# A change to a kernel

A Trainium2 kernel in Tile. Each change is traced through the code before it is run; then its result is given, and at the end why.

## The inputs

From the reference program:

~~~python
D_MODEL = 1024
BATCH = 1
SEQ = 1024
DEPTH = 2
GRID_W = 64
CTX_LEN = 256
EPS = 1e-6
DN_H = 4
DN_DK = 128
DN_DV = 128
SHORT_CONV = 3
GLA_H = 4
GLA_DK = 64
GLA_DV = 128
GLA_RANK = 16
GLA_TAU = 16.0
CHUNK = 64
REC_SIZES = (DN_H * DN_DK, DN_H * DN_DK, DN_H * DN_DV, DN_H * DN_DV, 2 * DN_H, 2 * DN_H,
             GLA_H * GLA_DK, GLA_H * GLA_DK, GLA_H * GLA_DV, GLA_H * GLA_DV, 2 * GLA_RANK)
REC_IN = sum(REC_SIZES)
REC_MIX = DN_H * DN_DV + GLA_H * GLA_DV
ATT_H = 8
ATT_KVH = 2
ATT_G = ATT_H // ATT_KVH
ATT_HD = 128
ATT_QKV = (ATT_H + 2 * ATT_KVH) * ATT_HD
Q_BLOCK = 128
ROPE_THETA = 10000.0
ROPE_PAIRS = ATT_HD // 4
D_FF = 2816
FFN_CONV = 3
kernel_name = 'hybrid_deltanet_gla_gqa_dit'
_drawn_inputs = setup_inputs
def setup_inputs(seed: int = 0) -> dict:
    key = jax.random.key(seed)
    ks = iter(jax.random.split(key, 32))
    f32 = jnp.float32
    def nrm(shape, scale):
        return jax.random.normal(next(ks), shape, f32) * scale
    def gain(shape):
        return 1.0 + nrm(shape, 0.02)
    NE = (DEPTH + 1) // 2
    NO = DEPTH // 2
    dt = jnp.exp(jax.random.uniform(next(ks), (NE, 2, DN_H), f32, math.log(1e-3), math.log(1e-1)))
    return {
        'x': nrm((BATCH, SEQ, D_MODEL), 1.0),
        'c': nrm((BATCH, D_MODEL), 1.0),
        'ctx': nrm((BATCH, CTX_LEN, D_MODEL), 1.0),
        'c_ctx': nrm((D_MODEL,), 1.0),
        'mod_w': nrm((DEPTH, D_MODEL, 6 * D_MODEL), 0.5 * D_MODEL ** -0.5),
        'mod_b': nrm((DEPTH, 6 * D_MODEL), 0.02),
        'rec_w_in': nrm((NE, D_MODEL, REC_IN), D_MODEL ** -0.5),
        'rec_conv': nrm((NE, SHORT_CONV, 2 * DN_H * DN_DK + DN_H * DN_DV), 0.5),
        'dn_a_log': jnp.log(jax.random.uniform(next(ks), (NE, 2, DN_H), f32, 1.0, 16.0)),
        'dn_dt_bias': dt + jnp.log(-jnp.expm1(-dt)),
        'dn_norm': gain((NE, DN_DV)),
        'gla_w2': nrm((NE, 2, GLA_RANK, GLA_H * GLA_DK), GLA_RANK ** -0.5),
        'gla_b2': nrm((NE, 2, GLA_H * GLA_DK), 0.1),
        'gla_norm': gain((NE, GLA_DV)),
        'rec_w_out': nrm((NE, REC_MIX, D_MODEL), REC_MIX ** -0.5),
        'att_w_qkv': nrm((NO, D_MODEL, ATT_QKV), D_MODEL ** -0.5),
        'att_q_norm': gain((NO, ATT_HD)),
        'att_k_norm': gain((NO, ATT_HD)),
        'att_w_out': nrm((NO, ATT_H * ATT_HD, D_MODEL), (ATT_H * ATT_HD) ** -0.5),
        'ffn_w_up': nrm((DEPTH, D_MODEL, 2 * D_FF), D_MODEL ** -0.5),
        'ffn_conv': nrm((DEPTH, FFN_CONV, D_FF), 0.5),
        'ffn_w_down': nrm((DEPTH, D_FF, D_MODEL), D_FF ** -0.5),
        'final_norm': gain((D_MODEL,)),
    }
def setup_inputs(seed=0):
    import zlib
    import numpy as np
    out = dict(_drawn_inputs(seed))
    spreads = {}
    factors = {'ctx': 2.994,
     'c_ctx': 2.677,
     'dn_norm': 8.0,
     'gla_b2': 8.0,
     'gla_norm': 8.0,
     'att_q_norm': 8.0,
     'att_k_norm': 8.0,
     'final_norm': 2.826}
    for name, (base, spread) in spreads.items():
        noise = np.random.default_rng([zlib.crc32(name.encode()), seed]).standard_normal(out[name].shape)
        drawn = base * np.exp(spread * noise) if base else spread * noise
        out[name] = __import__('jax').numpy.asarray(drawn.astype(out[name].dtype))
    for name, factor in factors.items():
        out[name] = (out[name] * factor).astype(out[name].dtype)
    return out
~~~

## The kernel

This version passes the check below. Parts that the changes do not touch are left out, as marked.

~~~python
from contextlib import ExitStack
import numpy as np
import concourse.bass as bass
import concourse.tile as tile
from concourse import mybir
from concourse._compat import with_exitstack
F32 = mybir.dt.float32
F32R = mybir.dt.float32r
I32 = mybir.dt.int32
AF = mybir.ActivationFunctionType
ALU = mybir.AluOpType
PSUM = bass.MemoryType.PSUM
DRAM = bass.MemoryType.DRAM
AX = mybir.AxisListType
D = 1024
KD = 8
NCTX = 256
NLAT = 1024
NT = NCTX + NLAT
NB = NT // 128
CHUNKS = [(0, 256), (256, 512), (768, 512)]
# ... lines 22 to 24 left out
EPS = 1e-6
# ... lines 26 to 37 left out
        same = (j // (2 * s)) == (i // (2 * s))
# ... lines 39 to 41 left out
    same = (j // 64) == (i // 64)
# ... lines 43 to 65 left out
):
    nc = tc.nc
    V, S, G, T = nc.vector, nc.scalar, nc.gpsimd, nc.tensor
# ... lines 69 to 72 left out
    def dump(name, ap):
        if dbg is not None and name in dbg:
            dma(dbg[name], ap)
    def act(o, i, f, bias=0.0, scale=1.0):
        S.activation(out=o, in_=i, func=f, bias=bias, scale=scale)
    def tt(e, o, a, b, op):
        e.tensor_tensor(out=o, in0=a, in1=b, op=op)
    def ts(e, o, a, s1, s2, op0, op1=None):
        if op1 is None:
            e.tensor_scalar(out=o, in0=a, scalar1=s1, scalar2=None, op0=op0)
        else:
            e.tensor_scalar(out=o, in0=a, scalar1=s1, scalar2=s2, op0=op0, op1=op1)
    def stt(e, o, a, s, b, op0, op1):
        e.scalar_tensor_tensor(out=o, in0=a, scalar=s, in1=b, op0=op0, op1=op1)
    def pool(stack, name, bufs, psum=False, side=None):
        kw = {"space": PSUM} if psum else {}
        return stack.enter_context(tc.tile_pool(name=name, bufs=bufs, reuse_waits="tile", side=side, **kw))
    const = pool(ctx, "const", 1)
    dr = ctx.enter_context(tc.tile_pool(name="dr", bufs=1, space=DRAM))
    ident = const.tile([128, 128], F32, name="ident")
    dma(ident, consts[:, C_ID:C_ID + 128])
    ones = const.tile([128, 128], F32, name="ones")
    V.memset(ones, 1.0)
    epsc = const.tile([128, 1], F32, name="epsc")
    V.memset(epsc, EPS)
    onec = const.tile([128, 1], F32, name="onec")
    V.memset(onec, 1.0)
# ... lines 100 to 111 stand in the diff
    sh_scr = [dr.tile([NB, 128, 4, 128], F32, name=f"sh_scr{h}") for h in range(4)]
    dd_scr = [dr.tile([2, NB, 128, 2, 128], F32, name=f"dd_scr{h}") for h in range(4)]
    nd_scr = [dr.tile([2, NB, 4, 32, 32], F32, name=f"nd_scr{h}") for h in range(4)]
    xd_scr = [dr.tile([2, 2, NB, 128, 32], F32, name=f"xd_scr{h}") for h in range(4)]
# ... lines 116 to 127 left out
    def hilo(pl, shape, name):
        return [pl.tile(shape, F32R, tag=f"{name}{e}", name=f"{name}{e}") for e in "hl"]
    def mm3(ps, wh, wl, xh, xl, first, last):
        T.matmul(ps, lhsT=wh, rhs=xh, start=first, stop=False)
        T.matmul(ps, lhsT=wh, rhs=xl, start=False, stop=False)
        T.matmul(ps, lhsT=wl, rhs=xh, start=False, stop=last)
    def split(hi, lo, src, lo_eng=None):
        S.copy(out=hi, in_=src)
        tt(lo_eng or G, lo, src, hi.bitcast(F32), ALU.subtract)
    def normalised(tmp, psp, tag, xs):
        n = xs.shape[-1]
        nb = n // 128
        sq = tmp.tile([128, KD, n], F32, tag="rm_sq", name="rm_sq", bufs=5 if tmp.name.startswith("tmpe") else 2 if tmp.name.startswith("tmpq") else 2)
        act(sq, xs, AF.Square)
        rs = tmp.tile([128, n], F32, tag="rm_rs", name="rm_rs", bufs=2)
        V.tensor_reduce(out=rs, in_=sq.rearrange("p k t -> p t k"), axis=AX.X, op=ALU.add)
        ps = psp.tile([128, 512], F32, tag=tag, name="rm_ps")
        pv = ps[:, 0:n].rearrange("p (b m) -> p b m", m=128)
        for b in range(nb):
            T.matmul(pv[:, b], lhsT=rs[:, b * 128:(b + 1) * 128], rhs=ones, start=True, stop=True)
        cs = tmp.tile([128, 2, nb, 1], F32, tag="rm_cs", name="rm_cs", bufs=2)
        ts(V, cs[:, 0], pv[:, :, 0:1], 1.0 / D, EPS, ALU.mult, ALU.add)
        G.tensor_tensor(out=cs[:, 1], in0=cs[:, 0], in1=nhalf[:, :, None].to_broadcast([128, nb, 1]), op=ALU.pow)
        dg = tmp.tile([128, nb, 128], F32, tag="rm_dg", name="rm_dg", bufs=2)
        for b in range(nb):
# ... lines 153 to 175 stand in the diff
            if k < 4:
                act(o[:, k], t[:, k], AF.Copy if sh is None else AF.Identity, bias=b_, scale=s_)
            elif k < 6:
                ts(G, o[:, k], t[:, k], s_, 1.0 if sh is None else b_, ALU.mult, ALU.mult if sh is None else ALU.add)
            else:
                ts(V, o[:, k], t[:, k], s_, 1.0 if sh is None else b_, ALU.mult, ALU.mult if sh is None else ALU.add)
    def modulate(t, s1, sh, hi, lo):
        scale_shift(t, t, s1, sh)
        for k in (0, 4):
            S.copy(out=hi[:, k:k + 4], in_=t[:, k:k + 4])
# ... lines 186 to 203 stand in the diff
        for k in range(KD):
            w = pool.tile([128, width], F32, tag="mw", name="mw", bufs=bufs)
            (eng or nc.sync).dma_start(out=w, in_=mod_w[l, k * 128:(k + 1) * 128, c0:c0 + width])
            for d in conds:
                s_ = sc[:, d, k:k + 1]
                if k == 0:
                    ts(V, acc[d], w, s_, None, ALU.mult)
# ... lines 211 to 213 left out
        def fin():
            for d in conds:
                ps = psp.tile([128, 512], F32, tag=tag, name="mps")
                w_ = 128 if width < 512 else 1
                for m in range(nm):
                    T.matmul(ps[:, m * w_:m * w_ + w_], lhsT=acc[d][:, m * 128:(m + 1) * 128], rhs=ones[:, 0:w_],
# ... lines 220 to 224 left out
                if idx in (1, 4):
                    ts(V, m_, m_, 1.0, None, ALU.add)
                if idx == 5:
                    ts(V, m_, m_, 0.5, None, ALU.mult)
        if late is None:
            fin()
        else:
            late.append(fin)
    def mod_chain(specs):
        late = []
        for sp in specs:
            for i, _ in enumerate(mod_steps(*sp, late=late)):
                if i == 1 and len(late) > 0:
                    late.pop(0)()
                yield
        for fin in late:
            fin()
    def mod_acc(*a):
        for _ in mod_steps(*a):
            pass
    def mcol(l, d, idx):
        return modc[l][d][:, idx * 8:idx * 8 + 8]
    hA = ExitStack()
# ... lines 248 to 254 stand in the diff
    pr = pool(pa, "pr", 2, psum=True, side="right")
    pj = pool(pa, "pj", 2, psum=True, side="right")
    pm = pool(pa, "pm", 3, psum=True, side="right")
    pt = pool(pa, "pt", 1, psum=True, side="right")
    with ExitStack() as p0:
        ini = p0.enter_context(tc.tile_pool(name="ini", bufs=1, reuse_waits="tile"))
        ld = p0.enter_context(tc.tile_pool(name="ld", bufs=2, reuse_waits="tile"))
        tmp = p0.enter_context(tc.tile_pool(name="tmp0", bufs=1, reuse_waits="tile"))
# ... lines 263 to 269 left out
        def transposed(n_rows, first):
            pst = pt.tile([128, 512], F32, tag="pt", name="pst")
            for i in range(n_rows):
                T.transpose(pst[:, i * 128:(i + 1) * 128], rows[first + i], ident)
            return pst
        pst = transposed(1, 0)
        V.tensor_copy(out=modb, in_=pst[:, 16:112])
        th = ini.tile([128, 2, 16], F32, name="th0")
        act(th[:, 0], pst[:, 0:16], AF.Tanh, scale=0.5)
        V.tensor_copy(out=th[:, 1], in_=pst[:, 0:16])
        ts(V, th[:, 0], th[:, 0], 1.0, 0.5, ALU.add, ALU.mult)
# ... lines 281 to 297 left out
        for s_ in range(5):
# ... lines 299 to 301 left out
            s1, sh = mcol(0, d, 1), mcol(0, d, 0)
            xin = [ld.tile([128, D], F32, tag="xin", name="xin", bufs=10) for _ in range(2)]
            st = ini.tile([128, 6], F32, tag="st", name="st", bufs=2)
            sq = tmp.tile([128, D], F32, tag="sq", name="sq")
# ... lines 306 to 314 left out
            hi, lo = hhi[ci][:, :, o:o + 256], hlo[ci][:, :, o:o + 256]
# ... lines 316 to 332 left out
        V.tensor_copy(out=conv_r, in_=pst[:, 0:36])
        V.tensor_copy(out=conv_f[:, 0].rearrange("p a b -> p (a b)"), in_=pst[:, 36:102])
        V.tensor_copy(out=b2c, in_=pst[:, 112:116])
        ts(V, nrmc, pst[:, 104:106], 0.5, None, ALU.mult)
        V.tensor_copy(out=conv_f[:, 1].rearrange("p a b -> p (a b)"), in_=pst[:, 128:194])
# ... lines 338 to 343 left out
    def load_w(src, n, wst, wsp, ncol=None, kst=4):
        out_ = []
        for hf in range(2):
            hi = wsp.tile([128, 4, n], F32R, tag="whi", name="whi")
            lo = wsp.tile([128, 4, n], F32R, tag="wlo", name="wlo")
            for k0 in range(0, 4, kst):
                st = wst.tile([128, kst, n], F32, tag="wst", name="wst")
                r0 = (hf * 4 + k0) * 128
                if ncol is not None:
                    G.memset(st, 0.0)
                for dst, col, m in (ncol or ((0, src, n),)):
                    dma(st[:, :, dst:dst + m], W[r0:r0 + kst * 128, col:col + m].rearrange("(k p) m -> p k m", p=128))
                split(hi[:, k0:k0 + kst], lo[:, k0:k0 + kst], st)
            out_.append((hi, lo))
        return out_
    def projb(pj, w, sub, ci, n):
        ps = pj.tile([128, 512], F32, tag="pj", name="pj")
        for k in range(KD):
            hi, lo = w[k // 4]
# ... lines 363 to 367 left out
    def proja(pj, w, b):
        ci, o = blk_of(b)
        ps = pj.tile([128, 512], F32, tag="pj", name="pj")
        for k in range(KD):
            hi, lo = w[k // 4]
# ... lines 373 to 380 left out
    def dn_step(h, d, n):
        b = (FORD, BORD)[d][n]
        dh = d * 4 + h
# ... lines 384 to 386 left out
        sh = db.tile([128, 4, 128], F32, tag=f"sh{d}", name="sh")
# ... lines 388 to 400 left out
        else:
            r = sh[:, 3]
        p2 = pr.tile([128, 128], F32, tag="p", name="p2")
        T.matmul(p2, lhsT=dd[:, 1], rhs=r, start=True, stop=True)
# ... lines 405 to 410 left out
        if n < NB - 1:
            sn = ds.tile([128, 128], F32, tag="S", name="sn", bufs=4)
            if st is not None:
                stt(V, sn, st, eT[:, b, dh:dh + 1], p3[:, 1], ALU.mult, ALU.add)
            else:
                S.copy(out=sn, in_=p3[:, 1])
        if st is not None:
            if (h, b) in seen:
                tt(G, q_, q_, o[:, b], ALU.add)
# ... lines 420 to 428 left out
            dump(f"o{h}", o)
    pend = []
    def dn_run(cnt):
        for _ in range(min(cnt, len(pend))):
# ... lines 433 to 444 stand in the diff
            idx, q4 = pieces.pop(0)
            mod_acc(pl, psp, tag, 0, idx, (0, 1), q4, 256)
    def gate_p(h8, pl, tag):
        gi, j = divmod(h8, 4)
        w = load_w((1536, 3088)[gi] + j * 128, 128, wst, wsp)
        for ci, (t0, n) in enumerate(CHUNKS):
            ps = projb(pj, w, 0, ci, n)
            gt = pl.tile([128, 512], F32, tag=tag, name="gt")
            act(gt[:, 0:n], ps[:, 0:n], AF.Tanh, scale=0.5)
            stt(V, gt[:, 0:n], gt[:, 0:n], 1.0, ps[:, 0:n], ALU.add, ALU.mult)
            dma(gate_scr[h8, :, t0:t0 + n], gt[:, 0:n])
    with loop:
# ... lines 457 to 467 left out
        ws = load_w(None, 128, wst, wsp, ((0, 3600, 32), (32, 2048, 16)))
        sm = cv.tile([48, NT], F32, tag="t1", name="sm")
        for ci, (t0, n) in enumerate(CHUNKS):
# ... lines 471 to 473 left out
        for b in range(NB):
            T.transpose(pst[:, b * 48:(b + 1) * 48], sm[:, b * 128:(b + 1) * 128], ident[0:48, 0:48])
        dma(sm_scr, sm[0:32])
        dab = ac.tile([128, NB, 16], F32, name="dab")
        V.tensor_copy(out=dab, in_=pst[:, 0:480].rearrange("p (b m) -> p b m", m=48)[:, :, 32:48])
# ... lines 479 to 500 left out
        def sumsq(pst, nb, dst):
            for b in range(nb):
                sq = lv.tile([128, 128], F32, tag="sq", name="sq", bufs=1)
# ... lines 504 to 506 left out
        kqs, ssqs, rrs, sks, grs, e2s, nds, xcs = {}, {}, {}, {}, {}, {}, {}, {}
# ... lines 508 to 546 left out
        def kk(h):
            kq = kqs[h]
            e2 = dn.tile([128, 2, NB, 2, 128], F32, tag="e2", name="e2")
            for bp in range(0, NB, 2):
# ... lines 551 to 554 left out
                for d in range(2):
                    for b in range(2):
                        stt(V, e2[:, d, bp + b], grs[h][d][:, bp + b:bp + b + 1].to_broadcast([128, 2, 128]),
# ... lines 558 to 567 left out
            M = lv.tile([104, 32, 32], F32, tag="M", name="M", bufs=1)
            act(M[0:64], raw_[0:64].rearrange("p j i -> p i j"), AF.Copy, scale=-1.0)
            act(M[64:104], raw_[64:104], AF.Copy, scale=-1.0)
            for d in range(2):
                dma(dd_scr[h][d, :, :, 0].rearrange("b p t -> p b t"), e2[:, d, :, 1])
            e2s[h], nds[h] = e2, (M, raw_)
        def q_tok(h):
# ... lines 575 to 577 left out
            ts(V, ssq[:, 1], ssq[:, 1], 4 * EPS, None, ALU.add)
            G.tensor_tensor(out=rr[:, 1], in0=ssq[:, 1], in1=nhalf.to_broadcast([128, NB]), op=ALU.pow)
            ts(V, rqs[:, h], rr[:, 1], 128 ** -0.5, None, ALU.mult)
            stt(V, rq2[:, h], rqs[:, h], 1.0 / 128, rqs[:, h], ALU.mult, ALU.mult)
        def v_all(h):
            vt = dn.tile([128, NT], F32, tag="gr", name="vt", bufs=2)
            conv_silu(load_qkv(2, h), 8 + h, vt)
            for b0, nb, pst in groups(vt):
                vtk = lv.tile([128, 4, 128], F32, tag="ktk", name="vtk")
                tt(V, vtk[:, 0:nb], pst[:, 0:nb * 128].rearrange("p (b d) -> p b d", d=128),
# ... lines 588 to 594 stand in the diff
                t = tp[:, 0:n * j].rearrange("p (n m) -> p n m", m=j)
                tt(E, t, M[:, j + 1:32, j:j + 1].to_broadcast([104, n, j]),
                   M[:, j:j + 1, 0:j].to_broadcast([104, n, j]), ALU.mult)
                tt(E, M[:, j + 1:32, 0:j], M[:, j + 1:32, 0:j], t, ALU.add)
            E.memset(M.rearrange("p i k -> p (i k)")[:, 0:1024:33], 1.0)
            S.copy(out=Mt, in_=M.rearrange("p i k -> p k i"))
            xc = lv.tile([128, 2, 2, NB, 32], F32, tag="xc", name="xc", bufs=1)
            for d in range(2):
                for a, t in ((d, M), (1 - d, Mt)):
# ... lines 604 to 606 left out
        def expand(h, g):
            X = lv.tile([128, 4, 128], F32, tag="X", name="X", bufs=2)
            XT = lv.tile([128, 4, 128], F32, tag="XT", name="XT", bufs=2)
            for a, t in ((0, X), (1, XT)):
                for d in range(2):
                    tt(G, t[:, 2 * d:2 * d + 2].rearrange("p u (b k) -> p u b k", k=32),
                       xcs[h][:, a, d, 2 * g:2 * g + 2, None, :].to_broadcast([128, 2, 4, 32]),
                       bmask[:, None, :, None].to_broadcast([128, 2, 4, 32]), ALU.mult)
            return X, XT
        def level(h, g, l, X, XT):
# ... lines 617 to 620 left out
            tt(V, Y.rearrange("p (d u) n -> p d u n", d=2), py.rearrange("p (d u) n -> p d u n", d=2),
               lmask[:, :, l, None, :].to_broadcast([128, 2, 2, 128]), ALU.mult)
# ... lines 623 to 693 left out
        act(a8, a8, AF.Exp, scale=-1.0)
# ... lines 695 to 710 left out
        V.tensor_copy(out=Gt.rearrange("p a b -> p (a b)"), in_=psg[:, 80:160])
# ... lines 712 to 719 left out
        V.tensor_copy(out=grow, in_=pst[0:80, 0:128])
# ... lines 721 to 790 left out
    with ExitStack() as tl:
# ... lines 792 to 801 left out
        V.tensor_copy(out=ami, in_=amf)
# ... lines 803 to 808 left out
        def merge(h8, o=None):
# ... lines 810 to 814 left out
            for b in range(NB):
                sq = gm.tile([128, 128], F32, tag="msq", name="msq", bufs=2)
# ... lines 817 to 943 left out
    pa.close()
# ... lines 945 to 947 left out
    xp = pool(ctx, "xp", 1, side="right")
    xT = [None] + [xp.tile([128, KD, 512], F32, name=f"xT{i}") for i in (1, 2)]
    pu = pool(ctx, "pu", 5, psum=True)
    pd = pool(ctx, "pd", 3, psum=True)
    def ffn_ops(pl):
# ... lines 953 to 959 stand in the diff
        ht = [[u[:, :, c] for u in t] for t in ops[2]]
        for o in range(0, 256, n):
            fs = []
# ... lines 963 to 969 stand in the diff
                yield
                for h, k in ((ha, 0), (ha, 4)) if a == 0 else ((hb, 4),):
                    p = k if a == 0 else 0
                    S.copy(out=h[0][:, p:p + 4, w], in_=sq[:, k:k + 4])
                    tt(V, h[1][:, p:p + 4, w], sq[:, k:k + 4], h[0][:, p:p + 4, w].bitcast(F32), ALU.subtract)
                yield
            f0, f1 = fs
            lo_, up_ = slice(0, 4), slice(4, 8)
            tt(V, f0[:, lo_], f1[:, lo_], f0[:, lo_], ALU.subtract)
            tt(G, f1[:, lo_], f1[:, up_], f1[:, lo_], ALU.subtract)
            tt(V, f1[:, up_], f1[:, up_], f0[:, lo_], ALU.subtract)
            tt(G, f0[:, up_], f0[:, up_], f1[:, up_], ALU.subtract)
            for i, t in ((0, f0[:, lo_]), (1, f1[:, up_]), (2, f1[:, lo_]), (3, f0[:, up_])):
                S.copy(out=ht[i][0][:, :, w], in_=t)
                tt(V if i != 2 else G, ht[i][1][:, :, w], t, ht[i][0][:, :, w].bitcast(F32), ALU.subtract)
            yield
    class Ffn:
        pass
# ... lines 988 to 992 left out
    def silu_conv(l, f, t1, raw, n):
        cw = [conv_f[:, l, t, f:f + 1] for t in range(3)]
        act(t1, raw[:, 1:n + 1], AF.Copy, scale=cw[1])
        stt(V, t1, raw[:, 0:n], cw[0], t1, ALU.mult, ALU.add)
        stt(V, t1, raw[:, 2:n + 2], cw[2], t1, ALU.mult, ALU.add)
        act(raw[:, 1:n + 1], t1, AF.Tanh, scale=0.5)
        stt(V, t1, raw[:, 1:n + 1], 1.0, t1, ALU.add, ALU.mult)
    def load(p, src):
        st = p.st.tile([128, KD, 128], F32, tag="st", name="st")
        dma(st, src)
        return st
    def w_up(l, col):
# ... lines 1005 to 1011 stand in the diff
        V.memset(raw[:, 1025:1026], 0.0)
        gs = {}
        def up(f):
            wgt = []
            for i in range(2):
                st = load(p, w_up(l, i * DFF + f * 128))
                k0 = 4 * i
                h = hilo(p.w, [128, KD - k0, 128], f"w{i}")
                S.copy(out=h[0], in_=st[:, k0:KD])
                tt(G, h[1], st[:, k0:KD], h[0].bitcast(F32), ALU.subtract)
                wgt.append((st, h))
# ... lines 1023 to 1025 left out
            def split_s(i, t):
                hs[i] = hilo(p.w, [128, 4, 128], f"s{i}")
                S.copy(out=hs[i][0], in_=t)
                tt(G, hs[i][1], t, hs[i][0].bitcast(F32), ALU.subtract)
# ... lines 1030 to 1047 left out
            for cs in (slice(0, 1), slice(1, 2)) if f < early else (slice(0, 2),):
# ... lines 1049 to 1057 left out
                tt(G, q5, q5, q3, ALU.add)
# ... lines 1059 to 1062 left out
            tt(G, t1h[:, 1], p5, t1h[:, 1], ALU.mult)
            return t1
        def gated(f, t1):
            ghi, glo = hilo(p.g, [128, 1024], "g")
# ... lines 1067 to 1071 left out
        def w_part(f, kp, dst=None):
            st = p.st.tile([128, 2, 128], F32, tag="sd", name="sd")
            dma(st, w_down(l, f)[:, kp:kp + 2])
            h = dst or hilo(p.wd, [128, 2, 128], "d")
            split(h[0], h[1], st)
            return h
        def downs(fs):
            for kp in range(0, KD, 2):
                hs = [w_part(f, kp) for f in fs]
# ... lines 1081 to 1086 stand in the diff
            for i, f in enumerate(fs):
                mm3(ps, hs[i][0][:, k % 2], hs[i][1][:, k % 2], gs[f][0][:, o1:o1 + m], gs[f][1][:, o1:o1 + m],
                    i == 0, i == len(fs) - 1)
            xs = xT[ci][:, k, o:o + m]
            stt(V, xs, ps, mcol(l, 0, 5)[:, k:k + 1], xs, ALU.mult, ALU.add)
        for f in range(NF):
            t1 = up(f)
            if f == 0 and hook is not None:
                hook()
            if f % 2 == 0 and f:
                downs((f - 2, f - 1))
            elif f == NF - 1:
                big = hilo(p.w, [128, KD, 128], "w0")
                w0 = [w_part(f - 1, kp, [u[:, kp:kp + 2] for u in big]) for kp in range(0, KD, 2)]
# ... lines 1101 to 1107 stand in the diff
                down((f,), w1[k // 2:k // 2 + 1], k, 1, 0, 512)
        for o in range(0, 512, sub):
            for k in range(KD):
                down((f - 1, f), (w0[k // 2], w1[k // 2]), k, 2 - l, o, sub)
        if l == 1:
            for o, m in ((0, 256), (256, 256)):
                for k in range(KD):
                    down((f,), w1[k // 2:k // 2 + 1], k, 2, o, m)
    def ffn_ctx(p, hx, fill):
# ... lines 1117 to 1128 left out
        def downs(fs):
            for hf in range(2):
                h = [weight(w_down(0, f), hf) for f in fs]
                fill()
                for k in range(4):
                    ps = pd.tile([128, 512], F32, tag="d", name="fd")[:, 0:256]
                    for i, f in enumerate(fs):
                        T.matmul(ps, lhsT=h[i][:, k], rhs=gl[f], start=i == 0, stop=i == len(fs) - 1)
                    xs = xT[0][:, hf * 4 + k]
# ... lines 1138 to 1159 left out
    p0 = ExitStack()
    h0s = ExitStack()
    if True:
        fa, fc = Ffn(), Ffn()
        xp0 = pool(p0, "xp0", 1)
        xT[0] = xp0.tile([128, KD, NCTX], F32, name="xT0")
        h0 = pool(h0s, "h0", 1)
        with ExitStack() as po:
            hC = pool(po, "hC", 1, side="right")
            tmp = pool(po, "tmpc", 1)
# ... lines 1170 to 1174 left out
            mp = pool(po, "mpc", 1)
# ... lines 1176 to 1186 left out
            def m_in(ci):
# ... lines 1188 to 1193 left out
                mh, ml_ = mhl[ci] = hilo(hC, [128, KD, n], f"m{ci}")
# ... lines 1195 to 1201 left out
            for _ in range(6):
                x_in(next(xs_))
            for ci in (0, 1, 2):
# ... lines 1205 to 1208 left out
                for dt in range(KD):
# ... lines 1210 to 1214 left out
                    else:
                        mh, ml_ = mhl[ci]
                        wh, wl = hilo(wo, [128, KD, 128], "wo")
                        split(wh, wl, st)
                        for i, k in enumerate(KORD):
                            mm3(ps[:, 0:n], wh[:, k], wl[:, k], mh[:, k], ml_[:, k], i == 0, i == KD - 1)
                    stt(V, xT[ci][:, dt], ps[:, 0:n], mcol(0, d, 2)[:, dt:dt + 1], xT[ci][:, dt], ALU.mult, ALU.add)
# ... lines 1222 to 1228 stand in the diff
        if stop == "C":
            return
        hEs = ExitStack()
        ops = ffn_ops(pool(hEs, "hE0", 1, side="right"))
        with ExitStack() as pf:
            fa.st = pool(pf, "fsta", 11)
            mp = pool(pf, "mpa", 1)
            mods = mod_chain([(mp, pd, "d", 1, i, (0, 1) if i < 2 else (0,), q, 256, 6, nc.gpsimd) for i in (1, 0, 2) for q in range(4)])
            fa.g = pool(pf, "fga", 6)
            fa.t = pool(pf, "fta", 2)
            step = ffn_ctx(fa, hx, lambda: next(mods, None))
            tmp = pool(pf, "tmpa", 1)
            prep = (None for ci in (1, 2) for _ in ffn_prep(0, ops, tmp, ci, 128))
# ... lines 1242 to 1247 stand in the diff
            for _ in mods:
                pass
            dump("xf0_0", xT[0])
        h0s.close()
    pf = ExitStack()
    p = Ffn()
    x0p = pool(p0, "x0p", 1)
    for nm, b in (("st", 2), ("w", 1), ("t", 1)):
        setattr(p, nm, pool(pf, f"f{nm}0", b, side="right"))
    def ctx_out():
        for o in range(0, NCTX, 128):
            xs = xT[0][:, :, o:o + 128]
            rb, sq = normalised(x0p, pd, "d", xs)
            tt(V, sq, xs, rb, ALU.mult)
            scale_shift(sq, sq, mcol(1, 1, 1), mcol(1, 1, 0))
            hi = x0p.tile([128, KD, 128], F32R, tag="xhi", name="xhi")
            lo = sq.bitcast(F32R)
            for k in (0, 4):
                S.copy(out=hi[:, k:k + 4], in_=sq[:, k:k + 4])
                tt(V, lo[:, k:k + 4], sq[:, k:k + 4], hi[:, k:k + 4].bitcast(F32), ALU.subtract)
# ... lines 1268 to 1277 stand in the diff
    hEs.close()
    if stop == "F0":
        return
    with ExitStack() as pq:
        kvp = pool(pq, "kvp", 1)
        kTh = kvp.tile([128, 2, NT], F32R, name="kTh")
        kTl = kvp.tile([128, 2, NT], F32R, name="kTl")
        vh = kvp.tile([128, NB, 256], F32R, name="vh")
        vl = kvp.tile([128, NB, 256], F32R, name="vl")
        with ExitStack() as pqq:
            hp = {i: pool(pqq, f"hQ{i}", 1, side="right") for i in (2, 1, 0)}
            wsp = pool(pqq, "qsp", 3)
            wst = pool(pqq, "qst", 2)
            hh = [hp[i].tile([128, KD, n], F32R, name=f"qhh{i}") for i, (_, n) in enumerate(CHUNKS)]
            hl = [hp[i].tile([128, KD, n], F32R, name=f"qhl{i}") for i, (_, n) in enumerate(CHUNKS)]
            def load_w(c0):
                out_ = []
                for hf in range(2):
                    hi = wsp.tile([128, 4, 256], F32R, tag="hi", name="qwh")
                    lo = wsp.tile([128, 4, 256], F32R, tag="lo", name="qwl")
                    st = wst.tile([128, 4, 256], F32, tag="st", name="qws")
                    dma(st, att_w_qkv[0, hf * 512:(hf + 1) * 512, c0:c0 + 256].rearrange("(k p) m -> p k m", p=128))
                    split(hi, lo, st)
                    out_.append((hi, lo))
                return out_
            def proj(w, b):
                ci, o = (0, b * 128) if b < 2 else ((1, (b - 2) * 128) if b < 6 else (2, (b - 6) * 128))
                ps = pu.tile([128, 2, 128], F32, tag="u", name="qps")
                for k in range(KD):
                    mm3(ps.rearrange("p a b -> p (a b)"), hh[ci][:, k, o:o + 128], hl[ci][:, k, o:o + 128],
                        w[k // 4][0][:, k % 4], w[k // 4][1][:, k % 4], k == 0, k == KD - 1)
                return ps
            for i, t in enumerate((hh[0], hl[0])):
                dma(t, x0_scr[i])
            w = load_w(1280)
            def v_proj(b):
# ... lines 1314 to 1321 stand in the diff
                    for f in range(2):
                        o1, o2 = e * 64 + f * 32, e * 64 + (1 - f) * 32
                        dma(nb_[:, a, 1, o1:o1 + 32], src[0, o2:o2 + 32].partition_broadcast(128))
            ts(V, nb_, nb_, 128 ** 0.5, None, ALU.mult)
            tab = [None, None]
            def load_tab(a):
                tab[a] = rp.tile([128, 2, 8, 128], F32, tag="tab", name="tab")
                dma(tab[a], rope)
                for e in range(2):
                    tt(G, tab[a][:, e], tab[a][:, e], nb_[:, a, e:e + 1].to_broadcast([128, 8, 128]), ALU.mult)
            def norm_rope(ps, b, a):
                sq = qt_.tile([128, 2, 128], F32, tag="sq", name="qsq")
                ss = qt_.tile([128, 2, 2], F32, tag="ss", name="qss")
                for h in range(2):
                    S.activation(out=sq[:, h], in_=ps[:, h], func=AF.Square, accum_out=ss[:, 0, h:h + 1])
                ts(V, ss[:, 0], ss[:, 0], 128 * EPS, None, ALU.add)
                G.tensor_tensor(out=ss[:, 1], in0=ss[:, 0], in1=nhalf.to_broadcast([128, 2]), op=ALU.pow)
                qn = qt_.tile([128, 2, 128], F32, tag="qn", name="qn")
                for h in range(2):
                    act(qn[:, h], ps[:, h], AF.Copy, scale=ss[:, 1, h:h + 1])
                if b < 2:
                    tt(V, qn, qn, nb_[:, a, 0:1].to_broadcast([128, 2, 128]), ALU.mult)
                    return qn
                C = tab[a][:, 0, b - 2:b - 1].to_broadcast([128, 2, 128])
                sq4 = sq.rearrange("p h (e f i) -> p h e f i", e=2, f=2)
                qn4 = qn.rearrange("p h (e f i) -> p h e f i", e=2, f=2)
                S4 = tab[a][:, 1, b - 2:b - 1].rearrange("p o (e f i) -> p o e f i", e=2, f=2)
                for f in range(2):
                    tt(G, sq4[:, :, :, f], qn4[:, :, :, 1 - f], S4[:, :, :, f].to_broadcast([128, 2, 2, 32]), ALU.mult)
# ... lines 1351 to 1391 stand in the diff
                        T.transpose(pt_[:, h * 128:(h + 1) * 128], qn[:, h], ident)
                    qh = qt_.tile([128, 2, 2, 128], F32R, tag="qh", name="qh")
                    pv = pt_[:, 0:256].rearrange("p (h t) -> p h t", h=2)
                    S.copy(out=qh[:, 0], in_=pv)
# ... lines 1396 to 1403 stand in the diff
            dump("aq", aq_scr)
        if stop == "Q":
            return
        with ExitStack() as pat:
# ... lines 1408 to 1415 left out
            scale = 128 ** -0.5
            def scores(qc, h, q2, qb):
                kvh = h // 4
                if q2 == 0 and qb == 0:
# ... lines 1420 to 1423 left out
                    oh[qc].append((ohi, olo))
# ... lines 1425 to 1429 left out
                for i, (k0, kn) in enumerate(KCH):
                    ps = pu.tile([128, 512], F32, tag="u", name="s2")
                    mm3(ps[:, 0:kn], q[:, 0, o:o + 128], q[:, 1, o:o + 128],
                        kTh[:, kvh, k0:k0 + kn], kTl[:, kvh, k0:k0 + kn], True, True)
# ... lines 1434 to 1438 left out
                for i, (k0, kn) in enumerate(KCH):
                    S.activation(out=P[:, k0:k0 + kn], in_=pcs[i][:, 0:kn], func=AF.Exp, bias=mx[:, 3:4],
                                 scale=scale, accum_out=mx[:, 4 + i:5 + i])
# ... lines 1442 to 1471 left out
            def proj_out(qc):
                ci = qc + 1
                for dt in range(KD):
                    st = wos.tile([128, KD, 128], F32, tag="st", name="awst")
                    dma(st, att_w_out[0, :, dt * 128:(dt + 1) * 128].rearrange("(k p) m -> p k m", p=128))
                    hi = wo.tile([128, KD, 128], F32R, tag="hi", name="awhi")
                    lo = wo.tile([128, KD, 128], F32R, tag="lo", name="awlo")
                    split(hi, lo, st, (G, G)[qc])
                    ps = (pd, pu)[qc].tile([128, 512], F32, tag="du"[qc], name="apo2")
                    for k in range(KD):
                        mm3(ps, hi[:, k], lo[:, k], oh[qc][k][0], oh[qc][k][1], k == 0, k == KD - 1)
                    stt(V, xT[ci][:, dt], ps, mcol(1, 0, 2)[:, dt:dt + 1], xT[ci][:, dt], ALU.mult, ALU.add)
                dump(f"xatt{ci}", xT[ci])
# ... lines 1485 to 1502 left out
        return
    with ExitStack() as pe:
        ops = ffn_ops(pool(pe, "hE1", 1, side="right"))
        p = Ffn()
# ... lines 1507 to 1513 stand in the diff
        ffn_run(1, p, ops, 1)
    with ExitStack() as pz:
        fz = pool(pz, "fz", 1)
        op = pool(pz, "oz", 8)
        fnb = fz.tile([128, D], F32, name="fnb")
        dma(fnb, final_norm.partition_broadcast(128))
        for ci in (1, 2):
            for b in range(4):
                ps2 = []
                st = op.tile([128, 4], F32, tag="st", name="zst")
                ot = op.tile([128, D], F32, tag="ot", name="ot")
                for hf in range(2):
                    ps = (pu, pd)[(hf if ci == 2 else 0)].tile([128, 512], F32, tag="ud"[(hf if ci == 2 else 0)], name="zt")
                    for k in range(4):
                        T.transpose(ps[:, k * 128:(k + 1) * 128], xT[ci][:, hf * 4 + k, b * 128:(b + 1) * 128], ident)
                    S.activation(out=ot[:, hf * 512:(hf + 1) * 512], in_=ps, func=AF.Square, bias=0.0, scale=1.0,
                                 accum_out=st[:, hf:hf + 1])
                    ps2.append(ps)
                tt(V, st[:, 2:3], st[:, 0:1], st[:, 1:2], ALU.add)
                ts(V, st[:, 2:3], st[:, 2:3], 1.0 / D, EPS, ALU.mult, ALU.add)
                G.tensor_tensor(out=st[:, 3:4], in0=st[:, 2:3], in1=nhalf, op=ALU.pow)
                for hf in range(2):
                    sl = slice(hf * 512, (hf + 1) * 512)
                    if hf and ci == 1:
                        act(ot[:, sl], ps2[hf], AF.Copy, scale=st[:, 3:4])
                        tt(G, ot[:, sl], ot[:, sl], fnb[:, sl], ALU.mult)
# ... lines 1540 to 1547 left out
def kernel(**inputs):
# ... lines 1549 to 1557 left out
    for name, a in given:
        arrays[f"in_{name}_dram"] = a
        args.append(nc.dram_tensor(f"in_{name}_dram", a.shape, _mybir.dt.from_np(a.dtype), kind="ExternalInput").ap())
    for i, (shape, dtype) in enumerate(_OUTS):
        dt = _mybir.dt.from_np(_np.dtype(dtype))
        args.append(nc.dram_tensor(f"out_{i}_dram", shape, dt, kind="ExternalOutput").ap())
# ... lines 1564 to 1568 left out
~~~

## The check

Each version is built for the chip and then run in the instruction-level simulator with its race detector on. The run must end, and the outputs must be finite and agree with the reference within bounds. A version can fail by a data race, a semaphore race, a deadlock, NaN or inf, wrong values, a read of memory that it has not written, or a refusal by the build. The simulator fills memory that was never written with NaN and refuses most reads of bytes that still belong to an earlier tile. Tile gives a tile its slot at its first write; tiles of one tag take their slots in the order in which the code first writes them, while other ready work may be reordered; a deadlock over slots is found when the kernel is built.

## Change 1, to the kernel above

~~~diff
--- before.py
+++ after.py
@@ -100,12 +100,14 @@
     nhalf = const.tile([128, 1], F32, name="nhalf")
     V.memset(nhalf, -0.5)
     sc = const.tile([128, 2, KD], F32, name="sc")
+    pa = ExitStack()
+    rcs = pool(pa, "rcs", 1, side="right")
     modc = [[const.tile([128, 48], F32, name=f"mod{l}{d}") for d in range(2)] for l in range(2)]
     modb = const.tile([128, 96], F32, name="modb")
-    conv_r = const.tile([128, 36], F32, name="conv_r")
+    conv_r = rcs.tile([128, 36], F32, name="conv_r")
     conv_f = const.tile([128, 2, 3, NF], F32, name="conv_f")
-    b2c = const.tile([128, 4], F32, name="b2c")
-    nrmc = const.tile([128, 2], F32, name="nrmc")
+    b2c = rcs.tile([128, 4], F32, name="b2c")
+    nrmc = rcs.tile([128, 2], F32, name="nrmc")
     g_scr = dr.tile([80, 128], F32, name="g_scr")
     sm_scr = dr.tile([32, NT], F32, name="sm_scr")
     ls_scr = dr.tile([4, 128, NT], F32, name="ls_scr")
@@ -153,23 +155,6 @@
             ts(V, dg[:, b], ident, cs[:, 1, b], None, ALU.mult)
         T.matmul(ps[:, 256:256 + n], lhsT=ones, rhs=dg.rearrange("p a b -> p (a b)"), start=True, stop=True)
         return ps[:, 256:256 + n][:, None, :].to_broadcast([128, KD, n]), sq
-    def normalised_pe(tmp, psp, tag, xs):
-        n = xs.shape[-1]
-        nb = n // 128
-        sq = tmp.tile([128, KD, n], F32, tag="rm_sq", name="rm_sq", bufs=5 if tmp.name.startswith("tmpe") else 2)
-        act(sq, xs, AF.Square)
-        ps = psp.tile([128, 512], F32, tag=tag, name="rm_ps")
-        for b in range(nb):
-            for k in range(KD):
-                T.matmul(ps[:, b:b + 1], lhsT=sq[:, k, b * 128:(b + 1) * 128], rhs=ones[:, 0:1], start=k == 0, stop=k == KD - 1)
-        cs = tmp.tile([128, 2, nb, 1], F32, tag="rm_cs", name="rm_cs", bufs=2)
-        ts(V, cs[:, 0], ps[:, 0:nb, None], 1.0 / D, EPS, ALU.mult, ALU.add)
-        G.tensor_tensor(out=cs[:, 1], in0=cs[:, 0], in1=nhalf[:, :, None].to_broadcast([128, nb, 1]), op=ALU.pow)
-        dg = tmp.tile([128, nb, 128], F32, tag="rm_dg", name="rm_dg", bufs=2)
-        for b in range(nb):
-            act(dg[:, b], ident, AF.Copy, scale=cs[:, 1, b])
-        T.matmul(ps[:, 256:256 + n], lhsT=ones, rhs=dg.rearrange("p a b -> p (a b)"), start=True, stop=True)
-        return ps[:, 256:256 + n][:, None, :].to_broadcast([128, KD, n]), sq
     def scale_shift(o, t, s1, sh):
         for k in range(KD):
             s_, b_ = s1[:, k:k + 1], (0.0 if sh is None else sh[:, k:k + 1])
@@ -186,18 +171,18 @@
         tt(V, lo[:, 0:4], t[:, 0:4], hi[:, 0:4].bitcast(F32), ALU.subtract)
         tt(G, lo[:, 4:6], t[:, 4:6], hi[:, 4:6].bitcast(F32), ALU.subtract)
         tt(V, lo[:, 6:8], t[:, 6:8], hi[:, 6:8].bitcast(F32), ALU.subtract)
-    def rms_mod(tmp, psp, tag, xt, n, s1, sh, hi, lo, w=256, norm=None, done=None):
+    def rms_mod(tmp, psp, tag, xt, n, s1, sh, hi, lo, w=256):
         for p0 in range(0, n, w):
             xs = xt[:, :, p0:p0 + w]
-            r, sq = (norm or normalised)(tmp, psp, tag, xs)
+            r, sq = normalised(tmp, psp, tag, xs)
             tt(V, sq, xs, r, ALU.mult)
             if lo is None:
                 scale_shift(hi[:, :, p0:p0 + w], sq, s1, sh)
             else:
                 modulate(sq, s1, sh, hi[:, :, p0:p0 + w], lo[:, :, p0:p0 + w])
-            if done is not None:
-                done(p0)
     def mod_steps(pool, psp, tag, l, idx, conds, part, width, bufs=2, eng=None, late=None):
+        if isinstance(pool, list):
+            pool = pool[0]
         c0 = idx * 1024 + part * width
         nm = width // 128
         acc = {d: pool.tile([128, width], F32, tag=f"macc{d}", name="macc", bufs=1 if late is None else 2) for d in conds}
@@ -248,7 +233,6 @@
     hpool = hA.enter_context(tc.tile_pool(name="hA", bufs=1, reuse_waits="tile"))
     hhi = [hpool.tile([128, KD, n], F32R, name=f"hhi{i}") for i, (_, n) in enumerate(CHUNKS)]
     hlo = [hpool.tile([128, KD, n], F32R, name=f"hlo{i}") for i, (_, n) in enumerate(CHUNKS)]
-    pa = ExitStack()
     loop = ExitStack()
     wst = pool(pa, "wst", 2)
     wsp = pool(pa, "wsp", 4)
@@ -433,12 +417,12 @@
             h, n = pend.pop(0)
             for d in range(2):
                 dn_step(h, d, n)
-    eG = const.tile([128, NB, 8], F32, name="eG")
-    nG = const.tile([128, NB, 8], F32, name="nG")
-    eT = const.tile([128, NB, 8], F32, name="eT")
-    ekc = const.tile([128, NB, 8], F32, name="ekc")
-    rq2 = const.tile([128, 4, NB], F32, name="rq2")
-    rqs = const.tile([128, 4, NB], F32, name="rqs")
+    eG = rcs.tile([128, NB, 8], F32, name="eG")
+    nG = rcs.tile([128, NB, 8], F32, name="nG")
+    eT = rcs.tile([128, NB, 8], F32, name="eT")
+    ekc = rcs.tile([128, NB, 8], F32, name="ekc")
+    rq2 = rcs.tile([128, 4, NB], F32, name="rq2")
+    rqs = rcs.tile([128, 4, NB], F32, name="rqs")
     pieces = [(2, q4) for q4 in range(4)]
     def mods(cnt, pl, psp, tag):
         for _ in range(min(cnt, len(pieces))):
@@ -588,7 +572,7 @@
                    sks[h][:, b0:b0 + nb, None].to_broadcast([128, nb, 128]), ALU.mult)
                 dma(shv[h][:, 3, b0:b0 + nb], vtk[:, 0:nb])
         def inverse(h):
-            (M, Mt), E = nds[h], G
+            (M, Mt), E = nds[h], V
             tp = Mt.rearrange("p i k -> p (i k)")
             for j in range(1, 31):
                 n = 31 - j
@@ -953,7 +937,7 @@
         Ah = hilo(pl, [128, KD, 2, 256], "a")
         Bh = hilo(pl, [128, 4, 2, 256], "b")
         return Ah, Bh, [hilo(pl, [128, 4, 2, 256], f"t{i}") for i in range(4)]
-    def ffn_prep(l, ops, tmp, ci, n, norm=None):
+    def ffn_prep(l, ops, tmp, ci, n):
         c = ci - 1
         ha = [u[:, :, c] for u in ops[0]]
         hb = [u[:, :, c] for u in ops[1]]
@@ -963,7 +947,7 @@
             w = slice(o, o + n)
             for a in range(2):
                 xs = xT[ci][:, :, a * 256 + o:a * 256 + o + n]
-                rb, sq = (norm or normalised)(tmp, pd, "d", xs)
+                rb, sq = normalised(tmp, pd, "d", xs)
                 tt(V, sq, xs, rb, ALU.mult)
                 scale_shift(sq, sq, mcol(l, 0, 4), mcol(l, 0, 3))
                 fs.append(sq)
@@ -1005,7 +989,7 @@
         return ffn_w_up[l, :, col:col + 128].rearrange("(k p) m -> p k m", p=128)
     def w_down(l, f):
         return ffn_w_down[l, f * 128:(f + 1) * 128].rearrange("p (k m) -> p k m", m=128)
-    def ffn_run(l, p, ops, early, hook=None):
+    def ffn_run(l, p, ops, early, hook=None, fill=lambda: None):
         Ah, Bh, Th = ops
         raw = p.t.tile([128, 1026], F32, name="fraw")
         V.memset(raw[:, 0:1], 0.0)
@@ -1081,6 +1065,7 @@
                 for ci in (1, 2):
                     for k in (kp, kp + 1):
                         down(fs, hs, k, ci, 0, 512)
+                    fill()
         def down(fs, hs, k, ci, o, m):
             o1 = (ci - 1) * 512 + o
             ps = pd.tile([128, 512], F32, tag="d", name="fd")[:, 0:m]
@@ -1101,7 +1086,14 @@
                 for k in range(KD):
                     down((f - 1,), w0[k // 2:k // 2 + 1], k, 1 + l, 0, 512)
             gated(f, t1)
-        w1 = [w_part(f, kp) for kp in range(0, KD, 2)]
+            fill()
+        if l == 0:
+            w1 = []
+            for e in range(2):
+                big = hilo(p.w, [128, 4, 128], f"s{e}")
+                w1 += [w_part(f, 4 * e + kp, [u[:, kp:kp + 2] for u in big]) for kp in (0, 2)]
+        else:
+            w1 = [w_part(f, kp) for kp in range(0, KD, 2)]
         sub = (256,512)[l]
         if l == 0:
             for k in range(KD):
@@ -1222,7 +1214,7 @@
                     for _ in range({(0, d): 1 for d in range(2, 6)}.get((ci, dt), 0)):
                         x_in(next(xs_))
                 dump(f"xmix{ci}", xT[ci])
-                mod_acc(mp, pd, "d", 0, (4, 3, 5)[ci], (0, 1), 0, 1024, 2, nc.gpsimd)
+                mod_acc(mp, pd, "d", 0, (4, 3, 5)[ci], (0, 1), 0, 1024)
                 if ci == 1:
                     hx = h0.tile([128, KD, NCTX], F32, tag="m0l", name="hx")
                     rms_mod(tmp, pd, "d", xT[0], NCTX, mcol(0, 1, 4), mcol(0, 1, 3), hx, None, w=128)
@@ -1242,6 +1234,7 @@
             for f in range(NF):
                 step(f)
                 next(prep, None)
+                next(mods, None)
                 next(mods, None)
             for _ in prep:
                 pass
@@ -1268,10 +1261,15 @@
             dma(x0_scr[0][:, :, o:o + 128], hi)
             dma(x0_scr[1][:, :, o:o + 128], lo)
         p0.close()
-        p.wd = pool(pw, "fwd0", 4)
+        p.wd = pool(pw, "fwd0", 3)
         p.g = pool(pw, "fg0", 2)
+        mq.append(pool(pw, "fm0", 1))
     with ExitStack() as pw:
-        ffn_run(0, p, ops, 0, ctx_out)
+        mq = []
+        mods = mod_chain([(mq, pd, "d", 1, i, (0,), q, 256) for i in (4, 3, 5) for q in range(4)])
+        ffn_run(0, p, ops, 0, ctx_out, lambda: next(mods, None))
+        for _ in mods:
+            pass
         for ci in (1, 2):
             dump(f"xf0_{ci}", xT[ci])
     pf.close()
@@ -1314,8 +1312,17 @@
                 ps = proj(w, b).rearrange("p a b -> p (a b)")
                 S.copy(out=vh[:, b], in_=ps)
                 tt(V, vl[:, b], ps, vh[:, b].bitcast(F32), ALU.subtract)
+            for b in range(2):
+                v_proj(b)
+            with ExitStack() as pt_q:
+                tmp = pool(pt_q, "tmpq", 2, side="right")
+                for ci in (1, 2):
+                    rms_mod(tmp, pd, "d", xT[ci], 512, mcol(1, 0, 1), mcol(1, 0, 0), hh[ci], hl[ci], w=256)
+                    for b in range(4 * ci - 2, 4 * ci + 2):
+                        v_proj(b)
+            rp = pool(pqq, "rp", 1, side="right")
             qt_ = pool(pqq, "qt", 3)
-            nb_ = kvp.tile([128, 2, 2, 128], F32, name="nb")
+            nb_ = rp.tile([128, 2, 2, 128], F32, name="nb")
             for a, src in ((0, att_q_norm), (1, att_k_norm)):
                 dma(nb_[:, a, 0], src[0].partition_broadcast(128))
                 for e in range(2):
@@ -1351,41 +1358,21 @@
                 tt(V, qn, qn, C, ALU.mult)
                 tt(V, qn, qn, sq, ALU.add)
                 return qn
-            def k_proj(b):
-                kn = norm_rope(proj(wk, b), b, 1)
+            LAT = range(NB)
+            load_tab(1)
+            w = load_w(1024)
+            for b in LAT:
+                kn = norm_rope(proj(w, b), b, 1)
                 pt_ = pd.tile([128, 512], F32, tag="d", name="ktr")
                 for h in range(2):
                     T.transpose(pt_[:, h * 128:(h + 1) * 128], kn[:, h], ident)
                 pv = pt_[:, 0:256].rearrange("p (h t) -> p h t", h=2)
                 S.copy(out=kTh[:, :, b * 128:(b + 1) * 128], in_=pv)
                 tt(V, kTl[:, :, b * 128:(b + 1) * 128], pv, kTh[:, :, b * 128:(b + 1) * 128].bitcast(F32), ALU.subtract)
-            for b in range(2):
-                v_proj(b)
-            with ExitStack() as pt_q:
-                tmp = pool(pt_q, "tmpq", 1, side="right")
-                for ci in (1, 2):
-                    def done(p0, ci=ci):
-                        v_proj(4 * ci - 2 + p0 // 128)
-                    rms_mod(tmp, pd, "d", xT[ci], 512, mcol(1, 0, 1), mcol(1, 0, 0), hh[ci], hl[ci], w=128,
-                            norm=normalised_pe, done=done)
-            wk = load_w(1024)
-            for b in range(2):
-                k_proj(b)
-            rp = pool(pqq, "rp", 1, side="right")
-            load_tab(1)
-            mq = pool(pqq, "mq", 1)
-            mods = mod_chain([(mq, pd, "d", 1, i, (0,), q, 256, 3) for i in (4, 3, 5) for q in range(4)])
-            def fill(n):
-                for _ in range(n):
-                    next(mods, None)
-            for b in range(2, NB):
-                fill(2)
-                k_proj(b)
             load_tab(0)
             for u in range(4):
                 w = load_w(u * 256)
                 for b in range(2, NB):
-                    fill(3)
                     qn = norm_rope(proj(w, b), b, 0)
                     pt_ = pd.tile([128, 512], F32, tag="d", name="qtr")
                     for h in range(2):
@@ -1396,8 +1383,6 @@
                     tt(V, qh[:, 1], pv, qh[:, 0].bitcast(F32), ALU.subtract)
                     for e in range(2):
                         dma(aq_scr[e, 2 * u:2 * u + 2, :, (b - 2) * 128:(b - 1) * 128].rearrange("h p t -> p h t"), qh[:, e])
-            for _ in mods:
-                pass
         if dbg is not None:
             dump("kTh", kTh)
             dump("vh", vh)
@@ -1507,7 +1492,7 @@
         ffn_pools(p, 1, pe, (("st", 2), ("w", 1), ("t", 1)))
         with ExitStack() as pr_:
             tmp = pool(pr_, "tmpe", 1)
-            g1, g2 = (ffn_prep(1, ops, tmp, ci, 128, normalised_pe) for ci in (1, 2))
+            g1, g2 = (ffn_prep(1, ops, tmp, ci, 128) for ci in (1, 2))
             for g in (g1,)*11+(g2,)*11:
                 next(g, None)
         ffn_pools(p, 1, pe, (("wd", 4), ("g", 2)))
~~~

### Trace

1. Hunks in order.
 - `pa` is created earlier and gains pool `rcs` (right side, bufs 1). `conv_r`, `b2c`, `nrmc` move into it.
 - `normalised_pe` is removed, with the `norm`/`done` arguments of `rms_mod`. `mod_steps` accepts a list as pool.
 - The old `pa` line goes. `eG`, `nG`, `eT`, `ekc`, `rq2`, `rqs` move to `rcs`.
 - `inverse` runs on V instead of G.
 - `ffn_prep` always uses `normalised`.
 - `ffn_run` gains `fill`, called in `downs` and after `gated`. At l=0 `w1` uses tags `s0`/`s1` of `p.w`.
 - `mod_acc` for layer 0 drops `2, nc.gpsimd`. The `ffn_ctx` loop has a second `next(mods, None)`.
 - `fwd0` goes from 4 to 3 bufs. Pool `fm0` is added through `mq`, and layer 1 indices 4, 3, 5 are computed in `ffn_run(0)`.
 - Q phase: `tmpq` with w=256, `rp` holds `nb_`, `qt` opens later, K runs over all ten blocks, and the old mod chain is gone.
 - Layer 1 prep uses `normalised`.

2. `rcs` lifetime. It is the first pool entered on `pa`, so `pa.close()` pops it last. Printed writers come while `pa` is open: `V.tensor_copy(out=conv_r, in_=pst[:, 0:36])`, `b2c`, `ts(V, nrmc, ...)`. Does a read follow the close? `dn_step` reads `eT` and `q_tok` writes `rqs`/`rq2`; both belong to the recurrent phase. `merge` is defined under `with ExitStack() as tl`, printed ahead of `pa.close()`. Its body, and any read of `nrmc`, is left out. No printed line after the close names any of the nine tiles. `xp`, the next right-side pool printed, opens after the close, so the right-side stack order holds on the printed lines.

3. `inverse` on V. The operands are `M` and `Mt`, float32 in SBUF, all from partition 0 over 104 partitions, so the two SBUF inputs start in one quadrant, the case where the Trainium skill's VectorE page sees no hang. j=1: n=30, `t` is [104,30,1] in `Mt`. j=15: n=16, t is [104,16,15]. j=30: n=1, t is [104,1,30]. Each product reads column j and row j, and the update writes rows j+1.. and columns 0..j-1, so element by element it is the same arithmetic as on G. The in-place add has identical input and output patterns. The memset with step 33 over 1024 names 32 diagonal elements, legal on V. Same-engine read-after-write needs a wait on DVE; Tile generates dependencies from accesses, and all of these are tile accesses. Closed.

4. `mq` and names. `ctx_out` refers to `mq` and `pw`, both of the enclosing function and bound before `ffn_run(0, ...)` calls the hook. Could `pool[0]` be read from an empty list? `mod_chain` is a generator, so nothing runs before the first `next`. In the f=0 trip the order is `up(0)`, `hook()`, `gated`, `fill()`; `downs` first runs at f=2. `mq.append(...)` is in the hook, so it precedes the first `fill`. Closed. The earlier lambda over `mods` is drained by `for _ in mods` before the name is rebound.

5. Chain inside `ffn_run(0)`. There are 12 specs. Counting one yield per k (the yield line is left out) gives 96 steps. `fill` calls: `downs` at f=2,4..20 is 10 times with 4 kp and 2 ci, 80, plus 22 after `gated`, 102. Any remainder is drained by `for _ in mods` before `pw` closes.
 Slots: `macc0` has 2, since `late` is given. Spec n's `fin` is popped at i==1 of spec n+1, before spec n+2 writes its accumulator. `mw` has 2, and each is consumed by V in its own step. `fin` takes a `pd` tile at a point where no `down` group is open, because `fill()` follows the k loop. No cycle appears.
 Readers: indices 4 and 3 of layer 1 are read by `ffn_prep(1)`, index 5 by `ffn_run(1)`, all later. Indices 0, 1, 2 still come from the earlier chain. The second `next` there only moves steps forward.

6. `w1` in `s0`/`s1`. e=0: `w_part(f, 0)` and `w_part(f, 2)` into `big[:, 0:2]`, `big[:, 2:4]`. e=1: parts 4 and 6. `w1` has four entries, and `w1[k // 2]` with `k % 2` picks part k: k=0 gives entry 0, k=5 gives entry 2 column 1, k=7 gives entry 3 column 1. Tags `s0h`.. have the shape `split_s` uses, [128,4,128]. With one slot each, the new tiles wait for the matmuls of `up(21)`, which come earlier and do not depend on `w1`. `w0` lives in `w0h`/`w0l`, a different tag. Closed.

7. `fwd0` at 3. One kp takes two tiles per tag; the next kp takes slot 3 and then the first freed one. All `down` calls of a kp precede the next kp's `w_part`, so the wait is satisfiable. At l=0 the tail no longer needs four.

8. Space in `ffn_run(0)`. Added: `fm0` = macc0 2 × 1024 + mw 2 × 1024 = 4096 B. Freed: `fwd0` 2 tags × 1024 = 2048 B; constants 4 × 320 + 2 × 160 + 144 + 16 + 8 = 1768 B (1824 with padding to 32 B). Net about +224 to +280 B. Printed parts of the new version: xT 32768, operands 114688, st/sd 10240, w0/w1 12288, s0/s1 8192, fraw 4128, g 16384, wd 6144, fm0 4096: 208928 B, plus hidden tiles and constants.
 The old Q phase held 188416 (xT, h, kvp, weights) + 8192 (tab) + 5120 (mq) + 12384 (qt) + 2048 (nb) = 216160 B plus the old constants, and it built. That leaves at least roughly 9 KB for hidden temporaries. The total cannot be formed, so a small risk stays.

9. Space in Q. New `tmpq`: rm_sq 2 × 8192, rm_rs 2 × 1024, rm_dg 2 × 1024, rm_cs small: about 20.5 KB. While the old `tmpq` (about 9.2 KB) was live, `qt` (12.4 KB) and `nb` (2 KB) were too, 23.6 KB. Now both open after `tmpq` closes. Smaller. Later `rp` is 10 KB without `mq`, also smaller. `tmpe` gains 1 KB of rm_rs against 1.8 KB freed constants.

10. `normalised` with n=256. nb=2; columns 0:256 take two single matmuls, columns 256:512 the broadcast. Each is `start=True, stop=True`. The PSUM page says `first_mm` clears bits, not data, and nothing accumulates across these groups, so the cleared bits do no harm. `cs` is read as [128,1] scalars. n=128 in `ffn_prep` also fits.

11. V and K. `v_proj` reads `w`, still 1280's weights: blocks 0..1, then 2..5 for ci=1, 6..9 for ci=2, matching `proj`'s split, each after its `rms_mod`. Then `w = load_w(1024)`: with 3 slots its second half waits for the first half of 1280, released by the last `v_proj`, which needs nothing from it. K blocks 0..1 return on `if b < 2`, and 2..9 read `tab[1]`, loaded before the loop. `load_tab(0)` follows the last K use. `nb_` is written and scaled before `load_tab(1)`. Closed.

12. `mod_acc` on nc.sync. It is a plain float32 copy, legal on HWDGE, with the same buffer count of 2. V still consumes each `mw` in order.

13. Weighing. No fault is established. The riskiest new access is the `fm0` tiles through `mq[0]`, closed by `mq.append(pool(pw, "fm0", 1))` inside the hook that runs before the first `fill()`. What remains is unseen: a few hundred bytes in `ffn_run(0)` and hidden readers of `rcs` tiles. The forecast is a pass.

Verdict before the run: it passes the check (chance of passing: 84 in 100).

### Result

The version passed the check. It also gave the right result on a Trainium2 chip.

## Why change 1 passed

A near version deadlocked:

~~~text
DeadlockException: Deadlock detected!
Tile dh_17488 (needed by I-17490, InstTensorCopy from kernel.py::137) is waiting for a slot of tag 'dh' (without tag= or offset=, a tile's tag is its name) of pool 'fwd0' (bufs=3); all of that tag's slots are held by dh_17470, dh_17476, dh_17482.
If the tiles on a line above must be live at the same time, raise bufs= for their tag or give some of them another tag.
  line 1543, in kernel: with _tile.TileContext(nc, schedule_with_timeline_sim=True) as tc:
~~~

From that version to this one:

~~~diff
--- before.py
+++ after.py
@@ -1088,5 +1088,11 @@
             gated(f, t1)
             fill()
-        w1 = [w_part(f, kp) for kp in range(0, KD, 2)]
+        if l == 0:
+            w1 = []
+            for e in range(2):
+                big = hilo(p.w, [128, 4, 128], f"s{e}")
+                w1 += [w_part(f, 4 * e + kp, [u[:, kp:kp + 2] for u in big]) for kp in (0, 2)]
+        else:
+            w1 = [w_part(f, kp) for kp in range(0, KD, 2)]
         sub = (256,512)[l]
         if l == 0:
~~~

The place most likely to break is the end of layer 0, where `fwd0` drops from 4 slots to 3 (`p.wd = pool(pw, "fwd0", 3)`) while `w1` still holds four weight parts.

Without a `dst`, `w_part` takes its tiles from `hilo(p.wd, [128, 2, 128], "d")`, that is one `dh` and one `dl` each. The near version's `w1 = [w_part(f, kp) for kp in range(0, KD, 2)]` makes four, and no `down` call stands between them. All their matmul readers come later in the code: `down((f,), w1[k // 2:k // 2 + 1], k, 1, 0, 512)`, then the pass over `(w0[k // 2], w1[k // 2])`. The fourth `dh` therefore needs a slot that only a later reader can free. The message says this: `dh_17488` waits, and three `dh` tiles hold all of `fwd0 (bufs=3)`. The waiting InstTensorCopy is likely the `S.copy` in `split`.

The passing version takes the four parts at l=0 as slices of two [128, 4, 128] pairs, tags `s0` and `s1` of `p.w`, through `dst`. Their one slot each waits only for earlier tiles of those tags. In `downs`, two parts are live per `kp` and their readers precede the next pair, so 3 slots suffice.

The slot rule comes from the message and Tile's stated behaviour. The check and a separate chip run both passed.

The trace in hindsight. The forecast was right. Steps 6 and 7 decided it: `w1` goes to `s0`/`s1`, and three `fwd0` slots serve `downs`; "At l=0 the tail no longer needs four" is what the near run confirms. Step 13 ranked `mq[0]` as riskiest instead.

Step 2 is false in calling `xp` "the next right-side pool printed": `pr`, `pj`, `pm` and `pt` are right-side pools printed before it, in PSUM. The recounts of steps 5, 8 and 9 hold: 102 calls against 96 steps, 208928 B, 216160 B.

Step 2 rested on left-out readers of the `rcs` tiles, step 5 on the unprinted yield, step 6 on the unprinted users of `s0` and `s1`, and step 8 on hidden tiles. The result settles the outcome: everything fits, and no late reader of `rcs` does harm.

To carry over. When a pool's `bufs` is cut, count for each tag the tiles created before the first reader that could free one, in the tail code as well as in the main loop; a list that creates four tiles before any use needs four slots or tiles from elsewhere if no tile's last reader can run before the fourth is written.
